# Projection stage: more PSUM banks for the first input-projection tiles, with the sum of squares and the taking of results moved later

A Trainium2 kernel in raw Bass, reviewed for correctness before it was run.

## The reference

~~~python
import jax
import jax.numpy as jnp
from jax import lax
import numpy as np
D_MODEL = 1024
BATCH = 1
SEQ = 512
DEPTH = 1
HEAD_DIM = 64
RWKV_WIDTH = D_MODEL // 2
RWKV_HEADS = RWKV_WIDTH // HEAD_DIM
ATTN_WIDTH = D_MODEL - RWKV_WIDTH
ATTN_HEADS = ATTN_WIDTH // HEAD_DIM
MIX_WIDTH = RWKV_WIDTH + ATTN_WIDTH
DECAY_RANK = 64
ICLR_RANK = 64
GATE_RANK = 128
RWKV_SPLITS = (RWKV_WIDTH, 2 * RWKV_WIDTH, 3 * RWKV_WIDTH, 3 * RWKV_WIDTH + DECAY_RANK, 3 * RWKV_WIDTH + DECAY_RANK + ICLR_RANK)
RWKV_COLS = 3 * RWKV_WIDTH + DECAY_RANK + ICLR_RANK + GATE_RANK
IN_COLS = RWKV_COLS + 3 * ATTN_WIDTH
DILATED_PATTERNS = ((128, 1), (512, 4), (2048, 16))
ROPE_THETA = 10000.0
PEER_HEADS = 8
PEER_N_KEYS = 128
PEER_N_EXPERTS = PEER_N_KEYS * PEER_N_KEYS
PEER_QUERY_DIM = 256
PEER_SUBKEY_DIM = PEER_QUERY_DIM // 2
PEER_TOPK = 16
PEER_TOKEN_BLOCK = 128
RMS_EPS = 1e-6
GN_EPS = 64e-5
kernel_name = 'hybrid_rwkv7_dilated_attn_peer'
def rms_norm(x, g):
    xf = x.astype(jnp.float32)
    y = xf * lax.rsqrt(jnp.mean(xf * xf, axis=-1, keepdims=True) + RMS_EPS)
    return (y * g.astype(jnp.float32)).astype(x.dtype)
def rope(x):
    s, dh = x.shape[1], x.shape[-1]
    inv_freq = ROPE_THETA ** (-jnp.arange(0, dh, 2, dtype=jnp.float32) / dh)
    ang = jnp.arange(s, dtype=jnp.float32)[:, None] * inv_freq[None, :]
    cos = jnp.cos(ang)[None, :, None, :]
    sin = jnp.sin(ang)[None, :, None, :]
    xf = x.astype(jnp.float32)
    x1, x2 = xf[..., : dh // 2], xf[..., dh // 2:]
    return jnp.concatenate([x1 * cos - x2 * sin, x1 * sin + x2 * cos], axis=-1).astype(x.dtype)
def rwkv7_time_mix(z, mu, w0, w_up, a0, a_up, g_up, k_k, k_a, r_k, gn_w, gn_b):
    f32 = jnp.float32
    b, s, _ = z.shape
    zf = z.astype(f32)
    z_prev = jnp.pad(zf, ((0, 0), (1, 0), (0, 0)))[:, :-1]
    zm = zf + (z_prev - zf) * mu.astype(f32)
    r, k, v, wd, ad, gd = jnp.split(zm, RWKV_SPLITS, axis=-1)
    w_log = -jax.nn.softplus(-(w0.astype(f32) + jnp.tanh(wd) @ w_up.astype(f32))) - 0.5
    decay = jnp.exp(-jnp.exp(w_log))
    a = jax.nn.sigmoid(a0.astype(f32) + ad @ a_up.astype(f32))
    g = jax.nn.sigmoid(gd) @ g_up.astype(f32)
    def heads(t):
        return t.reshape(b, s, RWKV_HEADS, HEAD_DIM)
    kk = heads(k * k_k.astype(f32))
    kk = kk / jnp.maximum(jnp.sqrt(jnp.sum(kk * kk, axis=-1, keepdims=True)), 1e-12)
    k = k * (1.0 + (a - 1.0) * k_a.astype(f32))
    r_h, k_h, v_h, w_h, a_h = heads(r), heads(k), heads(v), heads(decay), heads(a)
    def step(state, inp):
        r_t, w_t, k_t, v_t, a_t, b_t = inp
        sa = jnp.einsum('bhij,bhj->bhi', state, a_t)
        state = (state * w_t[:, :, None, :] + sa[..., None] * b_t[:, :, None, :]
                 + v_t[..., None] * k_t[:, :, None, :])
        return state, jnp.einsum('bhij,bhj->bhi', state, r_t)
    xs = tuple(jnp.moveaxis(t, 1, 0) for t in (r_h, w_h, k_h, v_h, -kk, kk * a_h))
    state0 = jnp.zeros((b, RWKV_HEADS, HEAD_DIM, HEAD_DIM), f32)
    _, y = lax.scan(step, state0, xs)
    y = jnp.moveaxis(y, 0, 1)
    mean = jnp.mean(y, axis=-1, keepdims=True)
    var = jnp.mean(jnp.square(y - mean), axis=-1, keepdims=True)
    y = ((y - mean) * lax.rsqrt(var + GN_EPS)).reshape(b, s, RWKV_WIDTH) * gn_w.astype(f32) + gn_b.astype(f32)
    bonus = jnp.sum(r_h * k_h * r_k.astype(f32), axis=-1, keepdims=True) * v_h
    return ((y + bonus.reshape(b, s, RWKV_WIDTH)) * g).astype(z.dtype)
def dilated_window_partial(q, k, v, window, dilation):
    f32 = jnp.float32
    b, s, h, dh = q.shape
    n = window // dilation
    span = dilation * n
    sp = -(-s // span) * span
    nb = sp // span
    def to_blocks(t):
        t = jnp.pad(t.astype(f32), ((0, 0), (0, sp - s), (0, 0), (0, 0)))
        t = jnp.moveaxis(t.reshape(b, sp // dilation, dilation, h, dh), 2, 1)
        return t.reshape(b, dilation, nb, n, h, dh)
    def with_prev(t):
        prev = jnp.pad(t, ((0, 0), (0, 0), (1, 0), (0, 0), (0, 0), (0, 0)))[:, :, :-1]
        return jnp.concatenate([prev, t], axis=3)
    qb = to_blocks(q)
    kw = with_prev(to_blocks(k))
    vw = with_prev(to_blocks(v))
    scores = jnp.einsum('brnqhd,brnkhd->brnhqk', qb, kw) * (dh ** -0.5)
    qi = jnp.arange(n)[:, None]
    ki = jnp.arange(2 * n)[None, :]
    dist = n + qi - ki
    band = (dist >= 0) & (dist <= n)
    valid = band[None] & ((jnp.arange(nb)[:, None, None] > 0) | (ki[None] >= n))
    scores = jnp.where(valid[None, None, :, None], scores, -jnp.inf)
    m = jnp.max(scores, axis=-1)
    p = jnp.exp(scores - m[..., None])
    l = jnp.sum(p, axis=-1)
    num = jnp.einsum('brnhqk,brnkhd->brnqhd', p, vw)
    def from_blocks(t):
        rest = t.shape[4:]
        t = jnp.moveaxis(t.reshape(b, dilation, sp // dilation, *rest), 1, 2)
        return t.reshape(b, sp, *rest)[:, :s]
    return from_blocks(num), from_blocks(jnp.moveaxis(m, 3, 4)), from_blocks(jnp.moveaxis(l, 3, 4))
def dilated_mixture_attention(z):
    b, s, _ = z.shape
    q, k, v = jnp.split(z, 3, axis=-1)
    q = rope(q.reshape(b, s, ATTN_HEADS, HEAD_DIM))
    k = rope(k.reshape(b, s, ATTN_HEADS, HEAD_DIM))
    v = v.reshape(b, s, ATTN_HEADS, HEAD_DIM)
    parts = [dilated_window_partial(q, k, v, w, d) for (w, d) in DILATED_PATTERNS]
    m_all = jnp.stack([p[1] for p in parts])
    wts = jnp.exp(m_all - jnp.max(m_all, axis=0))
    num = sum(p[0] * wts[i][..., None] for i, p in enumerate(parts))
    den = sum(p[2] * wts[i] for i, p in enumerate(parts))
    return (num / den[..., None]).reshape(b, s, ATTN_WIDTH).astype(z.dtype)
def peer_ffn(x, w_q, sub_keys, u_tab, v_tab):
    f32 = jnp.float32
    b, s, d = x.shape
    q = jnp.einsum('bsd,dq->bsq', x, w_q).reshape(b, s, PEER_HEADS, 2, PEER_SUBKEY_DIM)
    scores = jnp.einsum('bshcq,ckq->bshck', q.astype(f32), sub_keys.astype(f32))
    top_s, top_i = lax.top_k(scores, PEER_TOPK)
    cand_s = (top_s[..., 0, :, None] + top_s[..., 1, None, :]).reshape(b, s, PEER_HEADS, PEER_TOPK * PEER_TOPK)
    cand_i = (top_i[..., 0, :, None] * PEER_N_KEYS + top_i[..., 1, None, :]).reshape(b, s, PEER_HEADS, PEER_TOPK * PEER_TOPK)
    best_s, pos = lax.top_k(cand_s, PEER_TOPK)
    expert = jnp.take_along_axis(cand_i, pos, axis=-1)
    gate = jax.nn.softmax(best_s, axis=-1).astype(x.dtype)
    t = b * s
    nblk = t // PEER_TOKEN_BLOCK
    xb = x.reshape(nblk, PEER_TOKEN_BLOCK, d)
    eb = expert.reshape(nblk, PEER_TOKEN_BLOCK, PEER_HEADS, PEER_TOPK)
    gb = gate.reshape(nblk, PEER_TOKEN_BLOCK, PEER_HEADS, PEER_TOPK)
    def eval_block(args):
        xc, ec, gc = args
        u = u_tab[ec]
        act = jax.nn.gelu(jnp.einsum('cd,chkd->chk', xc, u), approximate=False)
        return jnp.einsum('chk,chkd->cd', act * gc, v_tab[ec])
    y = lax.map(eval_block, (xb, eb, gb))
    return y.reshape(b, s, d)
def setup_inputs(seed: int = 0) -> dict:
    key = jax.random.key(seed)
    ks = jax.random.split(key, 22)
    L, D = DEPTH, D_MODEL
    f32 = jnp.float32
    def nrm(k, shape, scale):
        return jax.random.normal(k, shape, f32) * scale
    return {
        'x': nrm(ks[0], (BATCH, SEQ, D), 1.0),
        'norm_mix': 1.0 + nrm(ks[1], (L, D), 0.02),
        'w_in': nrm(ks[2], (L, D, IN_COLS), D ** -0.5),
        'rwkv_mu': jax.random.uniform(ks[3], (L, RWKV_COLS), f32),
        'rwkv_w0': jax.random.uniform(ks[4], (L, RWKV_WIDTH), f32, -6.0, -1.0),
        'rwkv_w_up': nrm(ks[5], (L, DECAY_RANK, RWKV_WIDTH), 0.1),
        'rwkv_a0': nrm(ks[6], (L, RWKV_WIDTH), 0.1),
        'rwkv_a_up': nrm(ks[7], (L, ICLR_RANK, RWKV_WIDTH), 0.5 * ICLR_RANK ** -0.5),
        'rwkv_g_up': nrm(ks[8], (L, GATE_RANK, RWKV_WIDTH), GATE_RANK ** -0.5),
        'rwkv_k_k': 0.85 + nrm(ks[9], (L, RWKV_WIDTH), 0.02),
        'rwkv_k_a': 1.0 + nrm(ks[10], (L, RWKV_WIDTH), 0.02),
        'rwkv_r_k': nrm(ks[11], (L, RWKV_HEADS, HEAD_DIM), 0.1),
        'rwkv_gn_w': 1.0 + nrm(ks[12], (L, RWKV_WIDTH), 0.02),
        'rwkv_gn_b': nrm(ks[13], (L, RWKV_WIDTH), 0.02),
        'w_out': nrm(ks[14], (L, MIX_WIDTH, D), MIX_WIDTH ** -0.5),
        'norm_ffn': 1.0 + nrm(ks[15], (L, D), 0.02),
        'peer_w_q': nrm(ks[16], (L, D, PEER_HEADS * PEER_QUERY_DIM), D ** -0.5),
        'peer_sub_keys': nrm(ks[17], (L, 2, PEER_N_KEYS, PEER_SUBKEY_DIM), PEER_SUBKEY_DIM ** -0.5),
        'peer_u': nrm(ks[18], (L, PEER_N_EXPERTS, D), D ** -0.5),
        'peer_v': nrm(ks[19], (L, PEER_N_EXPERTS, D), 0.5),
        'norm_final': 1.0 + nrm(ks[20], (D,), 0.02),
    }
def reference(x, norm_mix, w_in, rwkv_mu, rwkv_w0, rwkv_w_up, rwkv_a0, rwkv_a_up, rwkv_g_up,
              rwkv_k_k, rwkv_k_a, rwkv_r_k, rwkv_gn_w, rwkv_gn_b, w_out, norm_ffn,
              peer_w_q, peer_sub_keys, peer_u, peer_v, norm_final):
    h = x
    for layer in range(DEPTH):
        xn = rms_norm(h, norm_mix[layer])
        z = jnp.einsum('bsd,dc->bsc', xn, w_in[layer])
        y_rwkv = rwkv7_time_mix(z[..., :RWKV_COLS], rwkv_mu[layer], rwkv_w0[layer], rwkv_w_up[layer],
                                rwkv_a0[layer], rwkv_a_up[layer], rwkv_g_up[layer], rwkv_k_k[layer],
                                rwkv_k_a[layer], rwkv_r_k[layer], rwkv_gn_w[layer], rwkv_gn_b[layer])
        y_attn = dilated_mixture_attention(z[..., RWKV_COLS:])
        mixed = jnp.concatenate([y_rwkv, y_attn], axis=-1)
        h = h + jnp.einsum('bsm,md->bsd', mixed, w_out[layer])
        h = h + peer_ffn(rms_norm(h, norm_ffn[layer]), peer_w_q[layer], peer_sub_keys[layer],
                         peer_u[layer], peer_v[layer])
    return rms_norm(h, norm_final)
_drawn_inputs = setup_inputs
def setup_inputs(seed=0):
    import zlib
    import numpy as np
    out = dict(_drawn_inputs(seed))
    spreads = {}
    factors = {}
    for name, (base, spread) in spreads.items():
        noise = np.random.default_rng([zlib.crc32(name.encode()), seed]).standard_normal(out[name].shape)
        drawn = base * np.exp(spread * noise) if base else spread * noise
        out[name] = jnp.asarray(drawn.astype(out[name].dtype))
    for name, factor in factors.items():
        out[name] = (out[name] * factor).astype(out[name].dtype)
    return out
~~~

## The kernel before

This version passed the check below.

Parts that the change does not touch are left out, as marked.

~~~python
from contextlib import ExitStack
import concourse.bass as bass
import concourse.mybir as mybir
import numpy as np
F32 = mybir.dt.float32
F32R = mybir.dt.float32r
U32 = mybir.dt.uint32
ALU = mybir.AluOpType
ACT = mybir.ActivationFunctionType
AX = mybir.AxisListType.X
P = 128
D = 1024
T = 512
KT = D // P
TT = T // P
HD = 64
HP = 4
NHD = 2 * HP
C = 64
NCH = T // C
NRW = 14
NQK = 8
NV = 4
NWIN = NRW + NQK + NV
PH = 8
TOPK = 16
NKEY = 128
NCAND = 64
RAW = 4
RQ = 4
SPL = 3
KAPPA = float(np.exp(-0.5))
RMS_EPS = 1e-6
GN_EPS = 64e-5
LOWEST = -3.0e38
GT = TT - 1
TD = GT * P
SW = 64
NSW = TD // SW
NSEL = PH * TOPK
NEARLY = 30
NMID = 30
NAHEAD = NEARLY + NMID
NLATE = NKEY - NAHEAD
def route_tiles():
    tiles = [("h", 0), ("q", 0), ("q", 1)]
    m = 1
    for h in range(1, PH):
        tiles += [("q", 2 * h), ("q", 2 * h + 1)]
        for _ in range(1 if h <= 2 else 2):
            tiles.append(("h", m))
            m += 1
    return tiles + [("h", k) for k in range(m, NEARLY)]
ROUTE_TILES = route_tiles()
def route_source(dram, i):
    kind, m = ROUTE_TILES[i]
    return dram["wq_t"][m] if kind == "q" else dram["u_t"][:, m, :]
CONST_COLS = {}
def first_columns(m):
    return [t for t in range(C) if t // m % 2 == 0]
def build_constants():
# ... lines 62 to 71 left out
    put("iota", np.tile(np.arange(P), (P, 1)))
    starts = [0, 16, 24, 32, 40, 44, 48, 52] + list(range(56, 64))
    put("row_starts", np.tile(starts, (P, 1)))
# ... lines 75 to 105 left out
    put("keep", np.tile((np.arange(T) % C != 0), (P, 1)))
    return np.concatenate(parts, axis=1)
build_constants()
NCONST = max(b for _, b in CONST_COLS.values())
NKEEP = CONST_COLS["row_starts"][1]
NSCAN = CONST_COLS["level0_t"][1]
PARAM_COLS = {}
_at = 0
for _name, _n in (("g_mix", KT), ("mu", NRW), ("w0", HP), ("a0", HP), ("k_k", HP), ("k_a", HP), ("r_k", HP),
                  ("gn_w", HP), ("gn_b", HP), ("g_ffn", KT)):
    PARAM_COLS[_name] = (_at, _at + _n)
    _at += _n
NPARAM = _at
class Steps:
    def __init__(self, eng, own, counts):
        self.eng, self.own, self.counts, self.last = eng, own, counts, None
    def do(self, ins, signal=None):
        sem = self.own if signal is None else signal
        ins.then_inc(sem, 1)
        self.counts[sem.name] = self.counts.get(sem.name, 0) + 1
# ... lines 126 to 130 left out
def next_stage(nc, S):
    for s in S.cleared:
        nc.release_semaphore(s)
# ... lines 134 to 136 left out
def bc(ap, axis, n):
# ... lines 138 to 140 left out
    return ap.to_broadcast(shape)
def three_pass(nc, out, w_hi, w_lo, m_hi, m_lo, first, last):
    nc.tensor.matmul(out, w_hi, m_hi, start=first, stop=False)
    nc.tensor.matmul(out, w_hi, m_lo, start=False, stop=False)
    return nc.tensor.matmul(out, w_lo, m_hi, start=False, stop=last)
def stay_warm(nc, S, bank, n):
    for _ in range(n):
        nc.tensor.matmul(S.ps[:, bank, 0:P], S.const("ident"), S.const("ident"), start=True, stop=True)
def project(nc, S, dram):
    sem = S.sem
    with ExitStack() as ctx:
        def sb(name, shape, dt=F32):
            return ctx.enter_context(nc.sbuf_tensor(name, shape, dt))
        xt = sb("x_t", [P, KT, T])
        sq = S.qk
        rstd = sb("x_rstd", [P, T])
        rstd_col = sb("x_rstd_col", [P, TT])
        xn_hi = sb("xn_hi", [P, KT, T], F32R)
        xn_lo = sb("xn_lo", [P, KT, T], F32R)
        raw = sb("win_raw", [P, RAW, D])
        w_hi = sb("win_hi", [P, SPL, D], F32R)
        w_lo = sb("win_lo", [P, SPL, D], F32R)
        zb = sb("z_shift", [P, 2, T + 1])
        zd = sb("z_delta", [P, 2, T])
        tmp = sb("rope_tmp", [P, 2, T])
        rot = zd
        s_param, s_const, s_rest = sem("p_param"), sem("p_const"), sem("p_rest")
        s_rot, s_sin = [sem(f"p_rot{i}") for i in range(2)], sem("p_sin")
        s_sum = sem("p_sum")
        s_x = [sem(f"p_x{k}") for k in range(KT)]
        s_first = [sem(f"p_first{e}") for e in range(2)]
        s_raw = [sem(f"p_raw{i}") for i in range(RAW)]
        s_sq, s_ms, s_mean, s_rstd = sem("p_sq"), sem("p_ms"), sem("p_mean"), sem("p_rstd")
        s_xhi, s_xlo, s_col, s_colc, s_vmm = (sem("p_xhi"), sem("p_xlo"), sem("p_col"), sem("p_colc"),
                                              sem("p_vmm"))
        s_hi, s_lo, s_mm, s_out, s_zero = (sem("p_hi"), sem("p_lo"), sem("p_mm"), sem("p_out"),
                                                    sem("p_zero"))
        s_warm, s_hi_half, s_lo_half = sem("p_warm"), sem("p_hi_half"), sem("p_lo_half")
        NWARM = 15
        halves = [slice(e * D // 2, (e + 1) * D // 2) for e in range(2)]
        block = ctx.enter_context(nc.Block())
        def halves_of_heads():
            return [(a * HD + e * HD // 2, a * HD + (1 - e) * HD // 2) for a in range(2) for e in range(2)]
        @block.sync
        def _(sp):
            def swap(m):
                sp.wait_ge(s_out, NRW + m + 1)
                if m >= 2:
                    sp.wait_ge(s_sin, m - 1)
                for to, at in halves_of_heads():
                    sp.dma_start(rot[to:to + HD // 2, m % 2, :],
                                 S.qk[at:at + HD // 2, m, :]).then_inc(s_rot[m % 2], 16)
            for n in range(NWIN):
                if n >= RAW:
                    sp.wait_ge(s_lo, n - RAW + 1)
                if n:
                    sp.dma_start(raw[:, n % RAW, :], dram["win_t"][n]).then_inc(s_raw[n % RAW], 16)
                else:
                    for k in range(KT):
                        sp.dma_start(xt[:, k, :], dram["x_t"][k]).then_inc(s_x[k], 16)
                if NRW + 4 <= n < NRW + 4 + NQK:
                    swap(n - NRW - 4)
                if n == 1:
                    sp.dma_start(S.consts_late[:, :], dram["consts"][:, 0:NKEEP]).then_inc(s_const, 16)
                    sp.dma_start(S.consts[:, :], dram["consts"][:, NSCAN:]).then_inc(s_const, 16)
                    sp.dma_start(S.consts_scan[:, :], dram["consts"][:, NKEEP:NSCAN]).then_inc(s_const, 16)
                if n == 3:
                    sp.dma_start(S.up[:, :, :], dram["up"]).then_inc(s_rest, 16)
                    sp.dma_start(S.g_final[:, :], dram["g_final"]).then_inc(s_rest, 16)
        @block.gpsimd
        def _(pool):
            st = Steps(pool, S.own_pool, S.counts)
            st.do(pool.memset(zb[:, :, 0:1], 0.0), s_zero)
            for k in range(1, KT):
                pool.wait_ge(s_sq, k + 1)
                if k > 1:
                    pool.wait_ge(s_sum, k - 1)
                st.do(pool.tensor_tensor(sq[:, 0, :], sq[:, 0, :], sq[:, k, :], ALU.add), s_sum)
        @block.scalar
        def _(act):
            st = Steps(act, S.own_act, S.counts)
            act.dma_start(S.params[:, :], dram["params"]).then_inc(s_param, 16)
            for e in range(2):
                act.dma_start(raw[:, 0, halves[e]], dram["win_t"][0][:, halves[e]]).then_inc(s_first[e], 16)
            def high_x(k):
                act.wait_ge(s_x[k], 16)
                st.do(act.activation(xn_hi[:, k, :], xt[:, k, :], ACT.Copy, scale=S.param("g_mix", k)), s_xhi)
            def high_first(e):
                act.wait_ge(s_first[e], 16)
                st.do(act.activation(w_hi[:, 0, halves[e]], raw[:, 0, halves[e]], ACT.Copy), (s_hi_half, s_hi)[e])
            act.wait_ge(s_param, 16)
            for k in range(KT):
                high_x(k)
                if k in (0, 2):
                    high_first(k // 2)
            for n in range(1, NWIN):
                act.wait_ge(s_raw[n % RAW], 16 * ((n - (n % RAW == 0)) // RAW + 1))
                if n >= SPL:
                    act.wait_ge(s_mm, n - SPL + 1)
                st.do(act.activation(w_hi[:, n % SPL, :], raw[:, n % RAW, :], ACT.Copy), s_hi)
                if n == 1:
                    for k in range(KT):
                        st.do(act.activation(sq[:, k, :], xt[:, k, :], ACT.Square), s_sq)
                if n == SPL - 1:
                    act.wait_ge(s_mean, 2)
                    st.do(act.activation(rstd[:, :], rstd[:, :], ACT.Sqrt), s_rstd)
            act.wait_ge(s_rest, 32)
            act.wait_ge(s_colc, 1)
            for t in range(TT):
                act.wait_ge(s_vmm, t + 1)
                st.do(act.activation(S.v_tok[:, t, :], S.ps[:, 4 + t, :], ACT.Copy, scale=rstd_col[:, t:t + 1]))
        @block.vector
        def _(dve):
            st = Steps(dve, S.own_dve, S.counts)
            v = nc.vector
            def inverse_rms():
                dve.wait_ge(s_ms, 1)
                st.do(v.tensor_scalar(rstd[:, :], S.ps[:, 3, :], 1.0 / D, RMS_EPS, ALU.mult, ALU.add), s_mean)
                st.settle()
                st.do(v.reciprocal(rstd[:, :], rstd[:, :]), s_mean)
                dve.wait_ge(s_rstd, 1)
            def take(n):
                dve.wait_ge(s_mm, n + 1)
                if n >= NRW:
                    st.do(v.tensor_tensor(S.qk[:, n - NRW, :], S.ps[:, n % 3, :], rstd[:, :], ALU.mult), s_out)
                    return
                z, z_prev = zb[:, n % 2, 1:T + 1], zb[:, n % 2, 0:T]
                if n == 0:
                    dve.wait_ge(s_zero, 1)
                else:
                    st.settle()
                st.do(v.tensor_tensor(z, S.ps[:, n % 3, :], rstd[:, :], ALU.mult), s_out)
                st.settle()
                st.do(v.tensor_tensor(zd[:, n % 2, :], z_prev, z, ALU.subtract))
                st.settle()
                st.do(v.scalar_tensor_tensor(S.zm[:, n, :], zd[:, n % 2, :], S.param("mu", n), z, ALU.mult, ALU.add))
            def rope(m):
                dve.wait_ge(s_rot[m % 2], 64 * (m // 2 + 1))
                st.do(v.tensor_tensor(tmp[:, m % 2, :], rot[:, m % 2, :], S.const("sin"), ALU.mult), s_sin)
                st.do(v.tensor_tensor(S.qk[:, m, :], S.qk[:, m, :], S.const("cos"), ALU.mult))
                st.settle()
                st.do(v.tensor_tensor(S.qk[:, m, :], S.qk[:, m, :], tmp[:, m % 2, :], ALU.add))
            def low_x(k):
                dve.wait_ge(s_xhi, k + 1)
                st.do(v.scalar_tensor_tensor(xn_lo[:, k, :], xt[:, k, :], S.param("g_mix", k),
                                             xn_hi[:, k, :].bitcast(F32), ALU.mult, ALU.subtract), s_xlo)
            def low_first(e):
                dve.wait_ge((s_hi_half, s_hi)[e], 1)
                st.do(v.tensor_tensor(w_lo[:, 0, halves[e]], raw[:, 0, halves[e]],
                                      w_hi[:, 0, halves[e]].bitcast(F32), ALU.subtract), (s_lo_half, s_lo)[e])
            st.do(v.memset(zd[:, 0, 0:P], 0.0), s_warm)
            for k in range(KT):
                low_x(k)
                if k in (0, 2):
                    low_first(k // 2)
            for n in range(1, NWIN):
                dve.wait_ge(s_hi, n + 1)
                st.do(v.tensor_tensor(w_lo[:, n % SPL, :], raw[:, n % RAW, :], w_hi[:, n % SPL, :].bitcast(F32),
                                      ALU.subtract), s_lo)
                if n == SPL - 1:
                    inverse_rms()
                    take(0)
                if n == SPL:
                    take(1)
                if SPL <= n <= NRW + NQK:
                    take(n - 1)
                if n == SPL + 2:
                    dve.wait_ge(s_col, 1)
                    st.do(v.tensor_copy(rstd_col[:, :], S.ps[:, 7, :].rearrange("p (t x) -> p t x", x=P)[:, :, 0]),
                          s_colc)
                if NRW < n - 1 < NRW + NQK + 1:
                    rope(n - 2 - NRW)
        @block.tensor
        def _(pe):
            def square_sums():
                pe.wait_ge(s_const, 48)
                pe.wait_ge(s_sum, KT - 1)
                nc.tensor.matmul(S.ps[:, 3, :], S.const("ones"), sq[:, 0, :], start=True, stop=True).then_inc(s_ms, 1)
            pe.wait_ge(s_warm, 1)
            for i in range(NWARM):
                nc.tensor.matmul(S.ps[:, 7, 0:P], zd[:, 0, 0:P], zd[:, 0, 0:P], start=True, stop=True)
            for n in range(NWIN):
                if n == SPL + 1:
                    pe.wait_ge(s_rstd, 1)
                    for t in range(TT):
                        last = nc.tensor.transpose(S.ps[:, 7, t * P:(t + 1) * P], rstd[:, t * P:(t + 1) * P],
                                                   S.const("ident"))
                    last.then_inc(s_col, 1)
                pe.wait_ge(*((s_lo, n + 1) if n else (s_lo_half, 1)))
                if n < NRW + NQK:
                    if n >= 3:
                        pe.wait_ge(s_out, n - 2)
                    for k in range(KT):
                        w = slice(k * P, (k + 1) * P)
                        if n == 0 and k == KT // 2:
                            pe.wait_ge(s_lo, 1)
                        if n == 2 and k == 0:
                            square_sums()
                        if n == 0:
                            pe.wait_ge(s_xlo, k + 1)
                        last = three_pass(nc, S.ps[:, n % 3, :], w_hi[:, n % SPL, w], w_lo[:, n % SPL, w],
                                          xn_hi[:, k, :], xn_lo[:, k, :], k == 0, k == KT - 1)
                else:
                    kk = n - NRW - NQK
                    for t in range(TT):
                        x = slice(t * P, (t + 1) * P)
                        for j in range(2):
                            k, w = 2 * kk + j, slice(j * T, (j + 1) * T)
                            last = three_pass(nc, S.ps[:, 4 + t, :], xn_hi[:, k, x], xn_lo[:, k, x],
                                              w_hi[:, n % SPL, w], w_lo[:, n % SPL, w], k == 0, k == KT - 1)
                        if n == NWIN - 1:
                            last.then_inc(s_vmm, 1)
                if n < NWIN - 1:
                    last.then_inc(s_mm, 1)
            pe.wait_ge(s_mean, 1)
            stay_warm(nc, S, 3, 4)
def attend(nc, S, dram):
    sem = S.sem
    with ExitStack() as ctx:
        def sb(name, shape, dt=F32):
            return ctx.enter_context(nc.sbuf_tensor(name, shape, dt))
        R4 = 4
        NS = HP * TT
        sm = sb("scores", [P, R4, 2, T])
        pt = sb("probs_t", [P, 2, 2, TT, T])
        mx = sb("row_max", [P, 2 * NS])
        nmx = sb("neg_max", [P, 2 * NS])
        den = sb("row_sum", [P, 2 * NS])
        rden = sb("row_inv", [P, 2 * NS])
        bias = sb("bias_wide", [P, TT * P])
        ksq = sb("kk_square", [P, HP, T])
# ... lines 372 to 374 left out
        K, V, WA = S.zm[:, 4:8, :], S.zm[:, 8:12, :], S.zm[:, 12, :]
# ... lines 376 to 386 left out
        def v_parts(i):
            return [(i // 4, i % 4)] if i < 4 else [(1, 2 * (i - 5)), (1, 2 * (i - 5) + 1)] if 5 <= i <= 6 else []
        @block.gpsimd
        def _(pool):
# ... lines 391 to 403 left out
        def _(pe):
            def scores(i):
                p, t = at(i)
                for e in range(2):
                    h = slice(e * HD, (e + 1) * HD)
                    if i:
                        pe.wait_ge(s_bias, 2 * (i - 1) + e + 1)
                    nc.tensor.matmul(S.ps[:, e, 0:width(i)], S.qk[h, p, t * P:(t + 1) * P],
                                     S.qk[h, HP + p, 0:width(i)], start=True, stop=True).then_inc(s_sc, 1)
            def turn(i):
                pe.wait_ge(s_prob, 2 * (i + 1))
# ... lines 415 to 446 left out
            def turn_v(j):
                if j >= 2:
                    pe.wait_ge(*((s_vt, 4) if j % 2 == 0 else (s_vta, 4)))
                for q in range(TT):
                    last = nc.tensor.transpose(S.ps[:, 6 + j % 2, q * P:(q + 1) * P], V[:, j, q * P:(q + 1) * P],
# ... lines 452 to 497 left out
        def _(act):
            st = Steps(act, S.own_act, S.counts)
            def exps(i):
                act.wait_ge(s_neg, i + 1)
                for e in range(2):
                    n = 2 * i + e
                    st.do(act.activation(sm[:, i % R4, e, 0:width(i)], sm[:, i % R4, e, 0:width(i)], ACT.Exp,
                                         bias=nmx[:, n:n + 1], accum_out=den[:, n:n + 1]), s_exp)
            def take(i):
                p, t = at(i)
                act.wait_ge(s_tr, i + 1)
# ... lines 509 to 517 left out
            for i in range(1, NS + 4):
# ... lines 519 to 523 left out
                if i >= 4:
                    take(i - 4)
                    if i > 3 * TT and i % TT == 1:
                        pair(i // TT - 3)
                if i == NS:
# ... lines 529 to 576 left out
def scaled_half(S, dve, v, st, step, half, signal):
    x = slice(half * T // 2, (half + 1) * T // 2)
    n = slice(half * NCH // 2, (half + 1) * NCH // 2)
    R, K = S.zm[:, 0:4, :], S.zm[:, 4:8, :]
# ... lines 581 to 595 left out
    elif step == 4:
        st.do(v.tensor_tensor(S.bs[:, :, x], S.b_new[:, :, x], S.before[:, :, x], ALU.mult), signal)
    else:
        st.do(v.tensor_tensor(S.ks[:, :, x], S.k_new[:, :, x], S.before[:, :, x], ALU.mult), signal)
LATE_COUNT = 1 + 1 + (HP + 1) + 2 + 1 + 1
def prepare(nc, S, dram):
    sem = S.sem
    with ExitStack() as ctx:
        def sb(name, shape, dt=F32):
            return ctx.enter_context(nc.sbuf_tensor(name, shape, dt))
# ... lines 606 to 609 left out
        K, WA, G = S.zm[:, 4:8, :], S.zm[:, 12, :], S.zm[:, 13, :]
# ... lines 611 to 684 left out
def norm_step(S, dve, v, st, step, half):
# ... lines 686 to 697 left out
    elif step == 3:
# ... lines 699 to 702 left out
        st.do(v.reciprocal(var, var), S.y_var_ready)
    else:
        dve.wait_ge(S.y_std_ready, half + 1)
        st.do(v.tensor_tensor(y, y, bc(var, 2, HD), ALU.mult), S.y_normed)
def scan(nc, S, dram):
    sem = S.sem
    with ExitStack() as ctx:
        def sb(name, shape, dt=F32):
            return ctx.enter_context(nc.sbuf_tensor(name, shape, dt))
        HC = NCH // 2
        HW = C // 2
# ... lines 714 to 723 left out
        def prod(ch, o):
            return (early if ch < HC else late)[:, ch % HC, o, :, :]
        tc, xz = sb("inverse", [P, HC, HP, C]), sb("level_products", [P, HC, HP, C])
        S.y_sq = S.ks[:, 0:2, :].rearrange("p a (g i) -> p (a g) i", i=HD)
# ... lines 728 to 739 left out
        NL = 5
        FULL = HP * C
        HALF = HP * HW
# ... lines 743 to 753 left out
        def banks(ch):
            return (4, 5, 6, 7) if ch >= HC or ch % 2 == 0 else (0, 1, 2, 3)
        def earlier(ch):
            return max(ch - 1, 0) if ch <= HC else ch
        @block.sync
        def _(sp):
# ... lines 760 to 777 left out
        def _(pe):
            def by_head(out, lhs, rhs, start=True, stop=True):
                for j in range(HP):
                    for h in par:
                        last = nc.tensor.matmul(out[h, j, :], lhs(j, h), rhs(j, h), start=start and (stop or j == 0),
                                                stop=stop and (start or j == HP - 1))
                return last
            def columns(x, ch):
# ... lines 786 to 823 left out
            def inverses(half):
# ... lines 825 to 828 left out
                for level in range(NL):
# ... lines 830 to 836 left out
                    for c in range(HC):
                        if level == 0:
                            pe.wait_ge(s_turned, n + c + 1)
                        else:
                            pe.wait_ge(s_yadd, n - HC + c + 1)
                        by_head(cut(c, 0, HW), lambda j, h: lt[h, c, j, :],
# ... lines 843 to 847 left out
                    for c in range(HC):
# ... lines 849 to 851 left out
                        if level == NL - 1:
                            by_head(cut(c, HALF, HW), lambda j, h: xz[h, c, j, :],
                                    lambda j, h: tt[h, ch, j, HW:C]).then_inc(s_y, 1)
                        else:
                            by_head(cut(c, HALF, HW), lambda j, h: tt[h, ch, j, :],
                                    lambda j, h: xz[h, c, j, 0:HW]).then_inc(s_y, 1)
# ... lines 858 to 885 left out
            for ch in range(HC):
                def beside(place):
# ... lines 888 to 891 left out
                    elif place == 1:
                        with_k(HC + ch)
                    else:
                        turn_b_and_k(HC + ch)
                chain(ch, beside)
# ... lines 897 to 906 left out
        def _(act):
# ... lines 908 to 918 left out
            def inverses(half):
                for level in range(NL):
                    for c in range(HC):
# ... lines 922 to 927 left out
                        st.do(act.activation(
                            tt[:, ch].rearrange("p j (b w m) -> p j b w m", w=2, m=m)[:, :, :, 1, :],
                            cut(4 + c, 0, HW).rearrange("p j (b m) -> p j b m", m=m), ACT.Copy), s_turned)
                    if half and level == NL - 1:
                        act.wait_ge(S.y_var_ready, 1)
                        st.do(act.activation(S.y_var[:, 0, :], S.y_var[:, 0, :], ACT.Sqrt), S.y_std_ready)
# ... lines 934 to 952 left out
        def _(dve):
# ... lines 954 to 972 left out
            def inverses(half):
                for level in range(NL):
# ... lines 975 to 980 left out
                    for c in range(HC):
                        dve.wait_ge(s_y, n + c + 1)
                        if level == NL - 1:
                            to = tt[:, half * HC + c, :, HW:C]
                            st.do(v.tensor_tensor(to, to, cut(c, HALF, HW), ALU.add), s_yadd)
                        else:
                            to = tc[:, c].rearrange("p j (b w m) -> p j b w m", w=2, m=m)[:, :, :, 0, :]
                            st.do(v.tensor_tensor(to, to, cut(c, HALF, HW).rearrange("p j (b m) -> p j b m", m=m),
                                                  ALU.add), s_yadd)
                        if half and c == 1 and level < NL - 1:
                            norm_step(S, dve, v, st, level, 0)
                        if not half and c == HC - 1 and level < 2:
                            other_half((4, 2)[level])
                if half:
# ... lines 995 to 1035 left out
def finish(nc, S, dram):
    sem = S.sem
    KA, KB = range(HP, KT), range(HP)
    EARLY = 6
    with ExitStack() as ctx:
        def sb(name, shape, dt=F32):
            return ctx.enter_context(nc.sbuf_tensor(name, shape, dt))
        M = S.mixed
# ... lines 1044 to 1229 left out
        def _(pe):
# ... lines 1231 to 1241 left out
            def from_attention(o, i):
                k = KA[i]
                t, d = divmod(o, 2)
                x, w = slice(t * P, (t + 1) * P), slice(d * T, (d + 1) * T)
                three_pass(nc, S.ps[:, o, :], mx_hi[:, k, x], mx_lo[:, k, x], wa_hi[:, i, w], wa_lo[:, i, w],
                           i == 0, False)
            def from_rwkv(o, k):
                t, d = divmod(o, 2)
                x, w = slice(t * P, (t + 1) * P), slice(d * T, (d + 1) * T)
                last = three_pass(nc, S.ps[:, o, :], mx_hi[:, k, x], mx_lo[:, k, x], wb_hi[:, k, w], wb_lo[:, k, w],
                                  False, k == HP - 1)
                if k == HP - 1:
# ... lines 1254 to 1283 left out
            def ahead(ks):
                for k in ks:
                    pe.wait_ge(s_thi, 2 * (GT - 1) + k // 4 + 1)
                    pe.wait_ge(s_tlo, 2 * (GT - 1) + k // 4 + 1)
                    w = slice(k * P, (k + 1) * P)
                    three_pass(nc, S.ps[:, 0, 0:TD], S.u_hi[:, 0, w], S.u_lo[:, 0, w], S.xn_hi[:, k, 0:TD],
                               S.xn_lo[:, k, 0:TD], k == 0, k == KT - 1)
            for o in range(4, 8):
# ... lines 1292 to 1300 left out
def route(nc, S, dram):
    sem = S.sem
    NM = PH // 2
    TH = 2 * TT
    order = ROUTE_TILES
    SPLIT = 2
    NW = len(order)
    def after_head(h):
        return order.index(("q", 2 * h + 1)) + 1
    with ExitStack() as ctx:
        def sb(name, shape, dt=F32):
            return ctx.enter_context(nc.sbuf_tensor(name, shape, dt))
        raw = S.wq_raw
        w_hi = sb("wq_hi", [P, SPL, D], F32R)
        w_lo = sb("wq_lo", [P, SPL, D], F32R)
        keys = sb("sub_keys", [P, 2, NKEY])
        ahead = sb("hidden_route", [P, 3, TD])
# ... lines 1318 to 1338 left out
        s_hi, s_lo, s_mm, s_q, s_s, s_sev, s_top = (sem("q_hi"), sem("q_lo"), sem("q_mm"), sem("q_q"), sem("q_s"),
                                                    sem("q_sev"), sem("q_top"))
        s_sub, s_e, s_eq, s_mul, s_keys, s_tr, s_out = (
            sem("q_sub"), sem("q_e"), sem("q_eq"), sem("q_mul"), sem("q_keys"), sem("q_tr"), sem("q_out"))
        block = ctx.enter_context(nc.Block())
        @block.sync
        def _(sp):
            sp.dma_start(keys[:, :, :], dram["keys_t"]).then_inc(s_k, 16)
            for i in range(RQ, NW + RQ):
                if i - RQ >= SPLIT:
                    sp.wait_ge(s_lo, i - RQ - SPLIT + 1)
                src = route_source(dram, i) if i < NW else dram["u_t"][:, NEARLY + i - NW, :]
                sp.dma_start(raw[:, i % RQ, :], src).then_inc(s_raw[i % RQ], 16)
            for r in range(3):
                sp.wait_ge(s_ahead[r], 16 * len(range(r, NEARLY, 3)))
        @block.gpsimd
        def _(pool):
# ... lines 1356 to 1361 left out
            for n in range(SPLIT, NW):
                pool.wait_ge(s_hi, n - SPLIT + 1)
                st.do(pool.tensor_tensor(w_lo[:, n % SPL, :], raw[:, n % RQ, :], w_hi[:, n % SPL, :].bitcast(F32),
                                         ALU.subtract), s_lo)
                for m, after in enumerate((12, 21, 30)):
# ... lines 1367 to 1374 left out
        def _(act):
            st = Steps(act, S.own_act, S.counts)
            def take_scores(h):
# ... lines 1378 to 1380 left out
                for c in range(2):
                    st.do(act.activation(sc[:, h % 2, :, c, :],
                                         S.ps[:, 3 + c, :].rearrange("p (t k) -> p t k", k=NKEY), ACT.Copy), s_sev)
            def take(i):
                kind, m = order[i]
                if i:
                    act.wait_ge(s_mm, i)
                if kind == "q":
                    if m >= 4:
                        act.wait_ge(s_s, m // 2 - 1)
                    st.do(act.activation(qt[:, m % 4, :], S.ps[:, i % 3, :], ACT.Copy), s_q)
                else:
                    if m >= 3:
                        act.wait_ge(s_ahead[m % 3], 16 * (m // 3))
# ... lines 1395 to 1400 left out
            for i in range(NW + 2):
                if SPLIT <= i < NW:
                    act.wait_ge(s_raw[i % RQ], 16 * (i // RQ + 1))
                    if i >= SPL + SPLIT:
                        act.wait_ge(s_mm, i - SPL)
                    st.do(act.activation(w_hi[:, i % SPL, :], raw[:, i % RQ, :], ACT.Copy), s_hi)
                if i == NW:
                    for n in range(NW, NW + 2):
# ... lines 1409 to 1413 left out
                if i == NW:
                    for j, w in enumerate((1, 0, 2)):
                        act.wait_ge(s_tr, j + 1)
                        st.do(act.activation(S.tab[:, w, 0:TD], S.ps[:, 5 + w, 0:TD], ACT.Copy), s_out)
                if 1 <= i <= NW:
                    take(i - 1)
                if i >= 2:
                    store(i - 2)
# ... lines 1422 to 1425 left out
        def _(pe):
# ... lines 1427 to 1444 left out
            for n in range(1, NW):
                if n == NW - 1:
                    turn_tables()
                if n < SPLIT:
                    hi, lo = S.u_hi[:, n, :], S.u_lo[:, n, :]
                else:
                    pe.wait_ge(s_lo, n - SPLIT + 1)
                    hi, lo = w_hi[:, n % SPL, :], w_lo[:, n % SPL, :]
                if n >= 3:
                    pe.wait_ge(s_q, n - 2)
                tokens = T if order[n][0] == "q" else TD
                for k in range(KT):
                    w = slice(k * P, (k + 1) * P)
                    last = three_pass(nc, S.ps[:, n % 3, 0:tokens], hi[:, w], lo[:, w],
                                      S.xn_hi[:, k, 0:tokens], S.xn_lo[:, k, 0:tokens], k == 0, k == KT - 1)
                last.then_inc(s_mm, 1)
# ... lines 1461 to 1464 left out
        def _(dve):
# ... lines 1466 to 1510 left out
            for h in range(PH):
# ... lines 1512 to 1539 left out
                for t in range(TT):
                    last = v.max_index(pos[:, t, h, 8:16], best[:, t, h, 8:16], cand2[:, t, :])
                    st.do(last, s_top if t == TT - 1 else None)
                st.settle()
                if h % 2:
# ... lines 1545 to 1572 left out
def experts(nc, S, dram):
    sem = S.sem
    UR, SB = RQ, len(ROUTE_TILES)
    VR = 4
    GR, GN = 2, 4
    HR = 3
    GB = 3
    LAG = TOPK + 8
    BATCH = TOPK
    Q = 8
    R = 3
    NSTEP = TD // Q
    PER = SW // Q
    with ExitStack() as ctx:
        def sb(name, shape, dt=F32):
            return ctx.enter_context(nc.sbuf_tensor(name, shape, dt))
# ... lines 1589 to 1595 left out
        with ExitStack() as building:
            def sg(name, shape):
                return building.enter_context(nc.sbuf_tensor(name, shape, F32))
# ... lines 1599 to 1620 left out
        s_vhi, s_vlo, s_o, s_acc = sem("e_vhi"), sem("e_vlo"), sem("e_o"), sem("e_acc")
        s_ss, s_norm, s_root, s_sc, s_out = sem("e_ss"), sem("e_norm"), sem("e_root"), sem("e_sc"), sem("e_out")
        s_last = sem("e_last")
        s_usel = [sem(f"e_usel{i}") for i in range(GB)]
# ... lines 1625 to 1634 left out
        NH = NMID + NLATE
        def tile_of(n):
            return NAHEAD + n if n < NLATE else n - NLATE
        def out_bank(t, d):
            return 2 + 2 * t + d
# ... lines 1640 to 1643 left out
        def low_done(m):
            return (s_ulo_pool, m - 1) if m < NMID else (s_ulo, m - NMID + 1)
        def by_act(r):
            return r % 4 == 3
# ... lines 1648 to 1650 left out
        def _(sp):
            def load_u(m):
                if m >= UR and m < NH:
                    if m - UR >= 2:
                        sp.wait_ge(*low_done(m - UR))
# ... lines 1656 to 1685 left out
            for n in range(NKEY):
                if n % GN == 0 and n + GN < NKEY:
                    load_gates(n // GN + 1)
                load_u(NMID + UR + n)
# ... lines 1690 to 1693 left out
            for i, t in enumerate((GT, *range(GT))):
                for d in range(2):
                    w = slice(d * T, (d + 1) * T)
                    sp.wait_ge(s_sc, 2 * i + d + 1)
                    sp.dma_start(dram["out"][t * P:(t + 1) * P, w], S.h[:, t, w]).then_inc(s_out, 16)
            sp.wait_ge(s_out, 32 * TT)
        @block.gpsimd
        def _(pool):
            for m in range(2, NMID):
                if m % 4 == 2 and m > 2:
                    s = m // 4 - 1
                    pool.wait_ge(s_taken, PER * (s + 1))
# ... lines 1706 to 1729 left out
        def _(act):
# ... lines 1731 to 1743 left out
            def take_gates(r):
                s = r // PER
                if s >= 2 and r % PER == 0:
                    act.wait_ge(s_written[s % 2], 16 * (s // 2))
                act.wait_ge(s_used, r + 1)
# ... lines 1749 to 1788 left out
            for n in range(NKEY):
# ... lines 1790 to 1804 left out
                act.activation(a_hi[:, n % 2, :], act_g[:, n % 2, :], ACT.Copy).then_inc(s_ahi, 1)
                while dots < NSEL // BATCH and steps_before(n + 1) >= BATCH * (dots + 1) + 2:
                    selected(dots)
                    dots += 1
# ... lines 1809 to 1980 left out
def build(nc, dram):
    with ExitStack() as ctx:
        def sb(name, shape, dt=F32):
            return ctx.enter_context(nc.sbuf_tensor(name, shape, dt))
        S = Shared()
        S.counts = {}
        S.stage, S.cleared = [], []
        def stage_sem(name):
            S.stage.append(nc.alloc_semaphore(name=name))
            return S.stage[-1]
        S.sem = lambda name: ctx.enter_context(nc.semaphore(name))
# ... lines 1992 to 1997 left out
        S.ps = ctx.enter_context(nc.psum_tensor("ps", [P, 8, 512], F32))
# ... lines 1999 to 2009 left out
        with ExitStack() as front:
            def sf(name, shape, dt=F32):
                return front.enter_context(nc.sbuf_tensor(name, shape, dt))
# ... lines 2013 to 2016 left out
            with ExitStack() as until_finish:
                S.zm = until_finish.enter_context(nc.sbuf_tensor("z_mixed", [P, NRW, T], F32))
                S.gate = until_finish.enter_context(nc.sbuf_tensor("gate", [P, HP, T], F32))
# ... lines 2020 to 2025 left out
            with ExitStack() as rwkv:
                def sr(name, shape, dt=F32):
                    return rwkv.enter_context(nc.sbuf_tensor(name, shape, dt))
                with ExitStack() as until_scan:
                    S.consts = until_scan.enter_context(nc.sbuf_tensor("consts", [P, NCONST - NSCAN], F32))
                    S.up = until_scan.enter_context(nc.sbuf_tensor("up_weights", [P, 3, T], F32))
# ... lines 2032 to 2034 left out
                with ExitStack() as attn:
                    S.qk = attn.enter_context(nc.sbuf_tensor("qk", [P, NQK, T], F32))
                    S.v_tok = attn.enter_context(nc.sbuf_tensor("v_tok", [P, TT, T], F32))
# ... lines 2038 to 2041 left out
                with ExitStack() as chunks:
                    def sc(name, shape, dt=F32):
                        return chunks.enter_context(nc.sbuf_tensor(name, shape, dt))
# ... lines 2045 to 2059 left out
                with ExitStack() as attention_half:
                    S.wa_hi = attention_half.enter_context(nc.sbuf_tensor("wout_a_hi", [P, HP, D], F32R))
                    S.wa_lo = attention_half.enter_context(nc.sbuf_tensor("wout_a_lo", [P, HP, D], F32R))
# ... lines 2063 to 2073 left out
def kernel(**inputs):
# ... lines 2075 to 2109 left out
    dram = {k: nc.dram_tensor(f"in_{k}", v.shape, mybir.dt.from_np(v.dtype), kind="ExternalInput").ap()
            for k, v in arrays.items()}
    dram["out"] = nc.dram_tensor("out_h", (T, D), F32, kind="ExternalOutput").ap()
    gates = nc.dram_tensor("gate_matrix", (NSW, P, NKEY, SW), F32, kind="Internal").ap()
    dram["gates"] = gates
    dram["gates_in"] = gates.rearrange("s p j t -> p s j t")
    dram["hidden"] = nc.dram_tensor("hidden_ahead", (NAHEAD, P, TD), F32, kind="Internal").ap()
# ... lines 2117 to 2120 left out
~~~

## The change

The change gives each of the first six projection tiles a bank of its own, by using banks 4, 5 and 6 besides 0, 1 and 2, so that the tensor engine reuses no bank before tile 6. The sum of squares moves from tile 2 into tile 3, and the inverse RMS moves to the vector engine's trip 4, so the matmuls need not wait for the normalisation early on. A catch-up schedule on the vector engine then takes the waiting tiles over the next trips. After that the old rotation over three banks resumes.

~~~diff
--- before.py
+++ after.py
@@ -178,8 +178,12 @@
         s_warm, s_hi_half, s_lo_half = sem("p_warm"), sem("p_hi_half"), sem("p_lo_half")
         NWARM = 15
         halves = [slice(e * D // 2, (e + 1) * D // 2) for e in range(2)]
         block = ctx.enter_context(nc.Block())
+        AHEAD = 6
+        SUM_AT = 4
+        def z_bank(n):
+            return (0, 1, 2, 4, 5, 6)[n] if n < AHEAD else n % 3
         def halves_of_heads():
             return [(a * HD + e * HD // 2, a * HD + (1 - e) * HD // 2) for a in range(2) for e in range(2)]
         @block.sync
         def _(sp):
@@ -240,9 +244,9 @@
                 st.do(act.activation(w_hi[:, n % SPL, :], raw[:, n % RAW, :], ACT.Copy), s_hi)
                 if n == 1:
                     for k in range(KT):
                         st.do(act.activation(sq[:, k, :], xt[:, k, :], ACT.Square), s_sq)
-                if n == SPL - 1:
+                if n == SUM_AT + 1:
                     act.wait_ge(s_mean, 2)
                     st.do(act.activation(rstd[:, :], rstd[:, :], ACT.Sqrt), s_rstd)
             act.wait_ge(s_rest, 32)
             act.wait_ge(s_colc, 1)
@@ -261,16 +265,16 @@
                 dve.wait_ge(s_rstd, 1)
             def take(n):
                 dve.wait_ge(s_mm, n + 1)
                 if n >= NRW:
-                    st.do(v.tensor_tensor(S.qk[:, n - NRW, :], S.ps[:, n % 3, :], rstd[:, :], ALU.mult), s_out)
+                    st.do(v.tensor_tensor(S.qk[:, n - NRW, :], S.ps[:, z_bank(n), :], rstd[:, :], ALU.mult), s_out)
                     return
                 z, z_prev = zb[:, n % 2, 1:T + 1], zb[:, n % 2, 0:T]
                 if n == 0:
                     dve.wait_ge(s_zero, 1)
                 else:
                     st.settle()
-                st.do(v.tensor_tensor(z, S.ps[:, n % 3, :], rstd[:, :], ALU.mult), s_out)
+                st.do(v.tensor_tensor(z, S.ps[:, z_bank(n), :], rstd[:, :], ALU.mult), s_out)
                 st.settle()
                 st.do(v.tensor_tensor(zd[:, n % 2, :], z_prev, z, ALU.subtract))
                 st.settle()
                 st.do(v.scalar_tensor_tensor(S.zm[:, n, :], zd[:, n % 2, :], S.param("mu", n), z, ALU.mult, ALU.add))
@@ -287,8 +291,12 @@
             def low_first(e):
                 dve.wait_ge((s_hi_half, s_hi)[e], 1)
                 st.do(v.tensor_tensor(w_lo[:, 0, halves[e]], raw[:, 0, halves[e]],
                                       w_hi[:, 0, halves[e]].bitcast(F32), ALU.subtract), (s_lo_half, s_lo)[e])
+            def taken_after(n):
+                if n in (5, 6, 7, 8):
+                    return ((1, 2), (3,), (4, 5), (6,))[n - 5]
+                return (n - 1,) if SUM_AT + 4 < n <= NRW + NQK else ()
             st.do(v.memset(zd[:, 0, 0:P], 0.0), s_warm)
             for k in range(KT):
                 low_x(k)
                 if k in (0, 2):
@@ -296,16 +304,14 @@
             for n in range(1, NWIN):
                 dve.wait_ge(s_hi, n + 1)
                 st.do(v.tensor_tensor(w_lo[:, n % SPL, :], raw[:, n % RAW, :], w_hi[:, n % SPL, :].bitcast(F32),
                                       ALU.subtract), s_lo)
-                if n == SPL - 1:
+                if n == SUM_AT:
                     inverse_rms()
                     take(0)
-                if n == SPL:
-                    take(1)
-                if SPL <= n <= NRW + NQK:
-                    take(n - 1)
-                if n == SPL + 2:
+                for m in taken_after(n):
+                    take(m)
+                if n == SUM_AT + 5:
                     dve.wait_ge(s_col, 1)
                     st.do(v.tensor_copy(rstd_col[:, :], S.ps[:, 7, :].rearrange("p (t x) -> p t x", x=P)[:, :, 0]),
                           s_colc)
                 if NRW < n - 1 < NRW + NQK + 1:
@@ -319,27 +325,27 @@
             pe.wait_ge(s_warm, 1)
             for i in range(NWARM):
                 nc.tensor.matmul(S.ps[:, 7, 0:P], zd[:, 0, 0:P], zd[:, 0, 0:P], start=True, stop=True)
             for n in range(NWIN):
-                if n == SPL + 1:
+                if n == SUM_AT + 3:
                     pe.wait_ge(s_rstd, 1)
                     for t in range(TT):
                         last = nc.tensor.transpose(S.ps[:, 7, t * P:(t + 1) * P], rstd[:, t * P:(t + 1) * P],
                                                    S.const("ident"))
                     last.then_inc(s_col, 1)
                 pe.wait_ge(*((s_lo, n + 1) if n else (s_lo_half, 1)))
                 if n < NRW + NQK:
-                    if n >= 3:
-                        pe.wait_ge(s_out, n - 2)
+                    if n >= AHEAD:
+                        pe.wait_ge(s_out, n - 5 if n < AHEAD + 3 else n - 2)
                     for k in range(KT):
                         w = slice(k * P, (k + 1) * P)
                         if n == 0 and k == KT // 2:
                             pe.wait_ge(s_lo, 1)
-                        if n == 2 and k == 0:
+                        if n == 3 and k == 2:
                             square_sums()
                         if n == 0:
                             pe.wait_ge(s_xlo, k + 1)
-                        last = three_pass(nc, S.ps[:, n % 3, :], w_hi[:, n % SPL, w], w_lo[:, n % SPL, w],
+                        last = three_pass(nc, S.ps[:, z_bank(n), :], w_hi[:, n % SPL, w], w_lo[:, n % SPL, w],
                                           xn_hi[:, k, :], xn_lo[:, k, :], k == 0, k == KT - 1)
                 else:
                     kk = n - NRW - NQK
                     for t in range(TT):
~~~

## The check

The check is the build for the chip, then a run in the instruction-level simulator with its race detector on. The run must end, and the outputs must be finite and agree with the reference within bounds. The ways it can end:

A. it passes
B. a data race: two accesses to the same memory (SBUF, PSUM or DRAM) that nothing orders, a PSUM bank conflict among them
C. a semaphore race: a wait that different increments can meet, or an increment or clear that is not ordered with a wait and can change what the wait sees
D. deadlock or hang: instructions wait on each other for ever, whether the build finds the cycle, the simulator stops, or the run times out
E. NaN or inf turns up in an output or on the way
F. wrong values: finite, but they differ from the reference by more than the check allows
G. a read of memory that was never written or still holds another tile's data, or an access out of bounds
H. the build refuses the kernel: no space, an operand or instruction that the hardware rules do not allow, or a check of the builder such as low-precision accumulation
I. the chip stops the program with an error

## The review, before the run

**Banks.** `z_bank` gives tiles 0–5 the banks 0, 1, 2, 4, 5, 6, and tile n ≥ 6 the bank n % 3.
- Tiles 6, 7 and 8 reuse banks 0, 1 and 2. Their waits `s_out >= n - 5` (1, 2, 3) stand for takes 0, 1 and 2, which is right.
- From n = 9, `n - 2` is meant to stand for take n − 3, which is also right if every tile is taken in order.
- Banks 4–6 are next written by the V tiles at n ≥ 22, long after takes 3–5.
- Bank 7 holds the warm-up matmuls and then the transposes at n = 7. The vector engine copies it out at trip 9, before the V tiles.
- Bank 3 holds only the sum of squares, so `square_sums()` inside tile 3's open group in bank 4 does not clear that group's written-bits.

**Start of the normalisation.** No cycle here.
- PE at n = 3, k = 2 needs `s_sum >= 7`. Pool gives seven increments after the eight squares of ACT trip 1.
- DVE trip 4 issues its `w_lo` before `inverse_rms()`, so PE can run tile 4.
- ACT trip 5 needs `s_mm >= 3`, which is tile 2. It then waits `s_mean >= 2` and runs Sqrt, which releases `s_rstd`.
- PE at n = 7 waits for `s_rstd`, which has been given by then.

**Weights and raw slots.** The `s_hi`, `s_lo`, `s_raw` and `s_mm` counts per trip are unchanged. `w_lo` reuse is still covered by ACT's wait on `s_mm`.

**The takes.** This place deserves the least trust. The old code took every tile 0–21 once. The new list is:
- trip 4: tile 0
- trip 5: tiles 1, 2
- trip 6: tile 3
- trip 7: tiles 4, 5
- trip 8: tile 6, from `((1, 2), (3,), (4, 5), (6,))[n - 5]`
- trips 9–22: tile n − 1, that is 8–21, from `return (n - 1,) if SUM_AT + 4 < n <= NRW + NQK else ()`

Tile 7 appears nowhere. Trip 8 stops at 6 and trip 9 begins at 8. So `S.zm[:, 7, :]`, the last K tile, is never written. `s_out` gets 7 + 14 = 21 increments in the whole stage instead of 22.

**What the missing increment does.** After take m ≥ 8, `s_out` equals m rather than m + 1.
- PE's wait `s_out >= n - 2` then asks for take n − 2. DVE does that in trip n − 1, before it gives `s_lo` for tile n. PE therefore still advances, and it overwrites bank 1 at n = 10 with tile 7 unread. That is not a race, since both writes are the tensor engine's own matmuls from the same row tile, which complete in program order.
- SP's `swap(m)` waits `sp.wait_ge(s_out, NRW + m + 1)`, that is 15 + m. It now needs take 15 + m.
- DVE does take 15 + m in trip 16 + m, just before `rope(m)` in the same trip. Swaps 0–6 are therefore late but satisfied.
- `swap(7)` needs `s_out >= 22`. The last take is tile 21 in trip 22, and it leaves the count at 21.

At trip 23 DVE issues its `w_lo` and enters `rope(7)`, which waits for `s_rot[1]` at 64 · 4 = 256. Only `swap(7)` can supply the last 64. SP sits for ever on `s_out`, DVE sits on `s_rot[1]`, PE waits for `s_lo >= 25` at n = 24, and ACT and the stage's end wait behind them. The program cannot leave the projection stage.

**What would come later.** The unwritten `zm` tile 7 would be a read of uninitialised memory when a later stage uses K. That stage is never reached, so the stall comes first.

**Other races.** Takes 6 and 8 both use `zb` and `zd` slot 0. The `settle()` at the start of take 8 follows a later DVE instruction, so the order holds. With the shifted count the swaps read `qk` later than before, which is only safer. `rot` reuse is still guarded by `s_sin`. Shapes, dtypes and numerics are unchanged.

Chances: A 2%, B 1%, C 1%, D 92%, E 1%, F 1%, G 2%, H 0%, I 0%.

Forecast: D

## The result

The version deadlocked.

~~~text
DeadlockException: Deadlock detected!
simulate(): machine quiescent with 49 timeline(s) still parked — deadlock:
  core 0 I-1179: parked on DeviceAcquire { device: Engine { engine: PE, component: WAIT_STAGE }, role: OTHER, parts: DeviceParts { mask: 65535, mode: 0 } }
  core 0 I-1179: parked on SemWait { wait: SyncWait { sync_type: semaphore, id: 146, ant_name: Some("p_lo"), wait_mode: sem_ge_imm, wait_value: Some(25), wait_reg: None }, receive_overhead_ns: 29 }
  core 0 I-1180: parked on DeviceAcquire { device: Engine { engine: PE, component: WAIT_STAGE }, role: OTHER, parts: DeviceParts { mask: 65535, mode: 0 } }
  core 0 I-1181: parked on DeviceAcquire { device: Engine { engine: PE, component: WAIT_STAGE }, role: OTHER, parts: DeviceParts { mask: 65535, mode: 0 } }
  core 0 I-1182: parked on DeviceAcquire { device: Engine { engine: PE, component: WAIT_STAGE }, role: OTHER, parts: DeviceParts { mask: 65535, mode: 0 } }
  core 0 I-1183: parked on DeviceAcquire { device: Engine { engine: PE, component: WAIT_STAGE }, role: OTHER, parts: DeviceParts { mask: 65535, mode: 0 } }
  core 0 I-1184: parked on DeviceAcquire { device: Engine { engine: PE, component: WAIT_STAGE }, role: OTHER, parts: DeviceParts { mask: 65535, mode: 0 } }
  core 0 I-1185: parked on DeviceAcquire { device: Engine { engine: PE, component: WAIT_STAGE }, role: OTHER, parts: DeviceParts { mask: 65535, mode: 0 } }
  core 0 I-1186: parked on DeviceAcquire { device: Engine { engine: PE, component: WAIT_STAGE }, role: OTHER, parts: DeviceParts { mask: 65535, mode: 0 } }
  core 0 I-1196: parked on DeviceAcqu
~~~

## The repair

A later version passed the same check. Against the failing version:

~~~diff
--- before.py
+++ after.py
@@ -288,19 +288,19 @@
                 dve.wait_ge(s_xhi, k + 1)
                 st.do(v.scalar_tensor_tensor(xn_lo[:, k, :], xt[:, k, :], S.param("g_mix", k),
                                              xn_hi[:, k, :].bitcast(F32), ALU.mult, ALU.subtract), s_xlo)
             def low_first(e):
                 dve.wait_ge((s_hi_half, s_hi)[e], 1)
                 st.do(v.tensor_tensor(w_lo[:, 0, halves[e]], raw[:, 0, halves[e]],
                                       w_hi[:, 0, halves[e]].bitcast(F32), ALU.subtract), (s_lo_half, s_lo)[e])
             def taken_after(n):
                 if n in (5, 6, 7, 8):
-                    return ((1, 2), (3,), (4, 5), (6,))[n - 5]
+                    return ((1, 2), (3,), (4, 5), (6, 7))[n - 5]
                 return (n - 1,) if SUM_AT + 4 < n <= NRW + NQK else ()
             st.do(v.memset(zd[:, 0, 0:P], 0.0), s_warm)
             for k in range(KT):
                 low_x(k)
                 if k in (0, 2):
                     low_first(k // 2)
             for n in range(1, NWIN):
                 dve.wait_ge(s_hi, n + 1)
                 st.do(v.tensor_tensor(w_lo[:, n % SPL, :], raw[:, n % RAW, :], w_hi[:, n % SPL, :].bitcast(F32),
~~~

## Why

**The fault.** The vector engine's new list of takes leaves out tile 7.
- Trip 4 calls `take(0)`.
- Trips 5 to 8 use `return ((1, 2), (3,), (4, 5), (6,))[n - 5]`, which covers tiles 1 to 6.
- From trip 9, `return (n - 1,) if SUM_AT + 4 < n <= NRW + NQK else ()` yields 8 to 21.

The old code took each of tiles 0 to 21 once. Here one call is missing, so `s_out` ends the stage at 21 where the rest of the code counts on 22.

**Why it runs so far.** Takes 0 to 6 bring `s_out` to 7, and from then on take m leaves it at m instead of m + 1. PE's wait `n - 2` for tile n ≥ 10 then asks for take n − 2. That take is in vector trip n − 1, ahead of the `s_lo` that tile n needs anyway, so PE keeps going. SP's `sp.wait_ge(s_out, NRW + m + 1)` asks for 15 + m and is met by take 15 + m in vector trip 16 + m, just before `rope(m)`. Swaps 0 to 6 are late but all go out.

**Where it stops.** In code order:
- On the vector engine, the last increment of `s_out` is take 21 in trip 22, which leaves 21. `rope(7)` follows in trip 23 and waits on `s_rot[1]` for 64 · (7 // 2 + 1) = 256.
- On SP, `swap(7)` comes at n = NRW + 4 + 7 = 25. Its first line waits for `s_out` at 22, before the four transfers that would supply the last 64.

SP waits for an increment that no instruction remaining in the program can give. The vector engine waits for SP. Trip 24's `w_lo` is therefore never issued, and `s_lo` stays at 24.

PE at n = 24 waits for `s_lo` at n + 1 = 25. That is the line in the report: `"p_lo"`, `wait_value: Some(25)`. The further PE entries shown are parked on the PE `WAIT_STAGE` device. By the code, ACT leaves its loop and then waits on `s_vmm`, which PE gives only at n = 25. This is a missing increment with engines queued behind it, not a closed cycle of waits.

**The repair.** One line changes: `(6,)` becomes `(6, 7)`. Trip 8 now takes tile 7. That take needs `s_mm` at 8, so PE must have finished tile 7. PE can do so with `s_lo` from trip 7, `s_out` at 2 from trip 5 and `s_rstd` from earlier, so the repair adds no new cycle.

`s_out` is 8 after trip 8 and n after each of trips 9 to 22, so it ends at 22. `swap(7)` is met, `rope(7)` follows and trip 24 is reached. The repaired version passed.

This is a cure and not a silencing. The same line restores the write of `S.zm[:, 7, :]`, the last of the four K tiles in `S.zm[:, 4:8, :]`. Lowering the wait in `swap` by one would not have produced that data (not run).

The other parts of the change stay as they were in the passing version: `z_bank`, PE's waits on `s_out`, the later square sums and the later Sqrt. They are not the cause.

**Not settled.** The printed report is cut off, so it does not show the SP and vector waits. They are derived from the counts. What a run would do with the unwritten `zm` tile, if only the semaphore count were patched, is also not shown (not run).

## On a chip

It would hang on a chip as well: `s_out` cannot reach 22 there either, so SP and the engines behind it would never go on. This rests on the code's counts and on the Trainium skill's page "Debugging Trainium Hangs", which names an unsatisfiable set of semaphore waits as a cause of kernel hangs. No chip run is shown.

## The review in hindsight

The review was right. The deciding step was writing out the take list trip by trip, which gave "Tile 7 appears nowhere. Trip 8 stops at 6 and trip 9 begins at 8."

It then carried the missing increment into each waiter of `s_out`. That showed why PE and swaps 0 to 6 still get through and why only `swap(7)` fails. Its "PE waits for `s_lo >= 25` at n = 24" is the very wait the simulator printed. It also put the unwritten `zm` tile after the stall, which kept it from choosing G.

One small inaccuracy has no bearing on the outcome: "Bank 3 holds only the sum of squares". `stay_warm(nc, S, 3, 4)` also writes bank 3 at the end of the stage, behind `pe.wait_ge(s_mean, 1)`.

## What to carry to other kernels

When a regular loop schedule is replaced by a table for the first trips and a formula for the rest, list every index the two produce and check that each occurs exactly once, above all at the seam. Compare the total of increments with the largest value any engine waits for. A count that is short by one can be absorbed by slack for many trips and stall only the last waiter, so check the final wait as well as the ones near the edit.
